# Rope table and padded rings moved into the per-layer work pool; split-product weight stages and product order rearranged; first two output tiles of each output projection accumulated in two parts

A Trainium2 kernel in Tile, reviewed for correctness before it was run.

## The reference

~~~python
import math
import jax, jax.numpy as jnp
from jax import lax
import numpy as np
D_MODEL = 1024
BATCH = 1
SEQ = 256
DEPTH = 2
DEC_BATCH = 1
DEC_SEQ = 256
PAST_LEN = 128
N_META = 16
GRID_W = 64
BLOCK = 128
PAD = BLOCK - N_META
RET_HEADS = 4
RET_QK_DIM = 128
RET_V_DIM = 256
ATT_HEADS = 8
ATT_KV_HEADS = 2
ATT_HEAD_DIM = 128
D_FF = ((8 * D_MODEL + 3 * 256 - 1) // (3 * 256)) * 256
ROPE_BASE = 10000.0
NORM_EPS = 1e-6
RET_QK_W = RET_HEADS * RET_QK_DIM
RET_V_W = RET_HEADS * RET_V_DIM
ATT_Q_W = ATT_HEADS * ATT_HEAD_DIM
ATT_KV_W = ATT_KV_HEADS * ATT_HEAD_DIM
IN_SPLITS = (RET_QK_W, RET_QK_W, RET_V_W, RET_V_W, ATT_Q_W, ATT_KV_W, ATT_KV_W, D_MODEL, D_MODEL)
IN_WIDTH = RET_QK_W * 2 + RET_V_W * 2 + ATT_Q_W + ATT_KV_W * 2 + D_MODEL * 2
kernel_name = "hybrid_retention_gqa_encoder"
def _rms(x, gain=None):
    xf = x.astype(jnp.float32)
    y = xf * lax.rsqrt(jnp.mean(xf * xf, axis=-1, keepdims=True) + NORM_EPS)
    if gain is not None:
        y = y * gain.astype(jnp.float32)
    return y.astype(x.dtype)
def _rope(x, ang):
    half = x.shape[-1] // 2
    x1, x2 = x[..., :half], x[..., half:]
    c = jnp.cos(ang)[:, None, :].astype(x.dtype)
    s = jnp.sin(ang)[:, None, :].astype(x.dtype)
    return jnp.concatenate([x1 * c - x2 * s, x1 * s + x2 * c], axis=-1)
def _axial_rope(x, row_ang, col_ang):
    half = x.shape[-1] // 2
    return jnp.concatenate([_rope(x[..., :half], row_ang), _rope(x[..., half:], col_ang)], axis=-1)
def _inter_scan(qc, kc, vc, log_g, reverse):
    idx = jnp.arange(BLOCK, dtype=jnp.float32)
    if reverse:
        q_pow, k_pow = BLOCK - idx, idx
    else:
        q_pow, k_pow = idx + 1.0, BLOCK - 1.0 - idx
    q_dec = jnp.exp(log_g[:, None] * q_pow)[None, :, :, None]
    k_dec = jnp.exp(log_g[:, None] * k_pow)[None, :, :, None]
    chunk_dec = jnp.exp(log_g * BLOCK)[None, :, None, None]
    def step(state, inp):
        qi, ki, vi = inp
        out = jnp.einsum('bhid,bhdv->bhiv', qi * q_dec, state)
        state = state * chunk_dec + jnp.einsum('bhjd,bhjv->bhdv', ki * k_dec, vi)
        return state, out
    init = jnp.zeros((qc.shape[1], qc.shape[2], qc.shape[-1], vc.shape[-1]), jnp.float32)
    _, out = lax.scan(step, init, (qc, kc, vc), reverse=reverse)
    return out
def _retention_bidir(q, k, v, gamma):
    b, Lp, h, _ = q.shape
    nc = Lp // BLOCK
    def chunks(t):
        return t.reshape(b, nc, BLOCK, h, t.shape[-1]).transpose(1, 0, 3, 2, 4)
    qc, kc, vc = chunks(q), chunks(k), chunks(v)
    log_f, log_b = jnp.log(gamma[0]), jnp.log(gamma[1])
    idx = jnp.arange(BLOCK, dtype=jnp.float32)
    rel = idx[:, None] - idx[None, :]
    d_f = jnp.where(rel >= 0, jnp.exp(log_f[:, None, None] * jnp.maximum(rel, 0.0)), 0.0)
    d_b = jnp.where(rel < 0, jnp.exp(log_b[:, None, None] * jnp.maximum(-rel, 0.0)), 0.0)
    scores = jnp.einsum('cbhid,cbhjd->cbhij', qc, kc) * (d_f + d_b)
    out = jnp.einsum('cbhij,cbhjv->cbhiv', scores, vc)
    out = out + _inter_scan(qc, kc, vc, log_f, False) + _inter_scan(qc, kc, vc, log_b, True)
    return out.transpose(1, 0, 3, 2, 4).reshape(b, Lp, h, v.shape[-1])
def _block_attention(q, k, v):
    b, Lq, H, d = q.shape
    grp = H // ATT_KV_HEADS
    qb = q.reshape(b, Lq // BLOCK, BLOCK, ATT_KV_HEADS, grp, d).transpose(1, 0, 3, 4, 2, 5)
    scale = d ** -0.5
    def one_block(qi):
        s = jnp.einsum('bkgid,bjkd->bkgij', qi, k).astype(jnp.float32) * scale
        p = jax.nn.softmax(s, axis=-1).astype(v.dtype)
        return jnp.einsum('bkgij,bjkd->bkgid', p, v)
    o = lax.map(one_block, qb)
    return o.transpose(1, 0, 4, 2, 3, 5).reshape(b, Lq, H * d)
def _mixer(h, w_in, ret_decay, q_gain, k_gain, w_ret_o, w_att_o, w_out, ret_ang, row_ang, col_ang):
    b, L, _ = h.shape
    split_idx = tuple(int(i) for i in np.cumsum(IN_SPLITS)[:-1])
    proj = h @ w_in
    rq, rk, rv, rg, aq, ak, av, gr, ga = jnp.split(proj, split_idx, axis=-1)
    pad = ((0, 0), (PAD, 0), (0, 0), (0, 0))
    rq = _rope(rq.reshape(b, L, RET_HEADS, RET_QK_DIM), ret_ang).astype(jnp.float32)
    rk = _rope(rk.reshape(b, L, RET_HEADS, RET_QK_DIM), ret_ang).astype(jnp.float32) * (RET_QK_DIM ** -0.5)
    rv = rv.reshape(b, L, RET_HEADS, RET_V_DIM).astype(jnp.float32)
    gamma = 1.0 - jnp.exp2(-ret_decay.astype(jnp.float32))
    ret = _retention_bidir(jnp.pad(rq, pad), jnp.pad(rk, pad), jnp.pad(rv, pad), gamma)[:, PAD:]
    ret = _rms(ret).reshape(b, L, RET_V_W).astype(h.dtype)
    ret = (ret * jax.nn.silu(rg)) @ w_ret_o
    aq = _axial_rope(_rms(aq.reshape(b, L, ATT_HEADS, ATT_HEAD_DIM), q_gain), row_ang, col_ang)
    ak = _axial_rope(_rms(ak.reshape(b, L, ATT_KV_HEADS, ATT_HEAD_DIM), k_gain), row_ang, col_ang)
    av = av.reshape(b, L, ATT_KV_HEADS, ATT_HEAD_DIM)
    att = _block_attention(jnp.pad(aq, pad), ak, av)[:, PAD:]
    att = att @ w_att_o
    merged = jax.nn.sigmoid(gr) * ret + jax.nn.sigmoid(ga) * att
    return merged @ w_out
def _swiglu(h, w_ffn_in, w_ffn_out):
    a, u = jnp.split(h @ w_ffn_in, 2, axis=-1)
    return (jax.nn.silu(a) * u) @ w_ffn_out
def _trunk(x, meta_tokens, norm_mix, w_in, ret_decay, q_norm, k_norm, w_ret_o, w_att_o, w_out,
           norm_ffn, w_ffn_in, w_ffn_out, norm_final):
    b, S, _ = x.shape
    rows = S // GRID_W
    L = N_META + S
    h = jnp.concatenate([jnp.broadcast_to(meta_tokens.astype(x.dtype)[None], (b, N_META, D_MODEL)), x], axis=1)
    ret_inv = ROPE_BASE ** (-jnp.linspace(0.0, 1.0, RET_QK_DIM // 2, dtype=jnp.float32))
    ret_ang = jnp.arange(L, dtype=jnp.float32)[:, None] * ret_inv[None, :]
    zeros = jnp.zeros((N_META,), jnp.float32)
    row_ids = jnp.concatenate([zeros, jnp.repeat(jnp.arange(rows, dtype=jnp.float32), GRID_W)])
    col_ids = jnp.concatenate([zeros, jnp.tile(jnp.arange(GRID_W, dtype=jnp.float32), rows)])
    ax_half = ATT_HEAD_DIM // 2
    ax_inv = ROPE_BASE ** (-jnp.arange(ax_half // 2, dtype=jnp.float32) * 2.0 / ax_half)
    row_ang = row_ids[:, None] * ax_inv[None, :]
    col_ang = col_ids[:, None] * ax_inv[None, :]
    for l in range(DEPTH):
        h = h + _mixer(_rms(h, norm_mix[l]), w_in[l], ret_decay[l], q_norm[l], k_norm[l],
                       w_ret_o[l], w_att_o[l], w_out[l], ret_ang, row_ang, col_ang)
        h = h + _swiglu(_rms(h, norm_ffn[l]), w_ffn_in[l], w_ffn_out[l])
    return _rms(h, norm_final)[:, N_META:]
def setup_inputs(seed: int = 0) -> dict:
    key = jax.random.key(seed)
    ks = jax.random.split(key, 20)
    nrm = jax.random.normal
    base_decay = 5.0 + jnp.arange(RET_HEADS, dtype=jnp.float32)
    return {
        'x_prompt': nrm(ks[0], (BATCH, SEQ, D_MODEL), jnp.float32),
        'x_sample': nrm(ks[1], (DEC_BATCH, DEC_SEQ, D_MODEL), jnp.float32),
        'meta_tokens': nrm(ks[2], (N_META, D_MODEL), jnp.float32),
        'norm_mix': 1.0 + 0.02 * nrm(ks[3], (DEPTH, D_MODEL), jnp.float32),
        'w_in': nrm(ks[4], (DEPTH, D_MODEL, IN_WIDTH), jnp.float32) * D_MODEL ** -0.5,
        'ret_decay': base_decay[None, None, :] + 0.1 * nrm(ks[5], (DEPTH, 2, RET_HEADS), jnp.float32),
        'q_norm': 1.0 + 0.02 * nrm(ks[6], (DEPTH, ATT_HEAD_DIM), jnp.float32),
        'k_norm': 1.0 + 0.02 * nrm(ks[7], (DEPTH, ATT_HEAD_DIM), jnp.float32),
        'w_ret_o': nrm(ks[8], (DEPTH, RET_V_W, D_MODEL), jnp.float32) * RET_V_W ** -0.5,
        'w_att_o': nrm(ks[9], (DEPTH, ATT_Q_W, D_MODEL), jnp.float32) * ATT_Q_W ** -0.5,
        'w_out': nrm(ks[10], (DEPTH, D_MODEL, D_MODEL), jnp.float32) * D_MODEL ** -0.5,
        'norm_ffn': 1.0 + 0.02 * nrm(ks[11], (DEPTH, D_MODEL), jnp.float32),
        'w_ffn_in': nrm(ks[12], (DEPTH, D_MODEL, 2 * D_FF), jnp.float32) * D_MODEL ** -0.5,
        'w_ffn_out': nrm(ks[13], (DEPTH, D_FF, D_MODEL), jnp.float32) * D_FF ** -0.5,
        'norm_final': 1.0 + 0.02 * nrm(ks[14], (D_MODEL,), jnp.float32),
    }
def reference(x_prompt, x_sample, meta_tokens, norm_mix, w_in, ret_decay, q_norm, k_norm, w_ret_o,
              w_att_o, w_out, norm_ffn, w_ffn_in, w_ffn_out, norm_final):
    y_prompt = _trunk(x_prompt, meta_tokens, norm_mix, w_in, ret_decay, q_norm, k_norm, w_ret_o,
                      w_att_o, w_out, norm_ffn, w_ffn_in, w_ffn_out, norm_final)
    y_sample = _trunk(x_sample, meta_tokens, norm_mix, w_in, ret_decay, q_norm, k_norm, w_ret_o,
                      w_att_o, w_out, norm_ffn, w_ffn_in, w_ffn_out, norm_final)
    return (y_prompt, y_sample)
_drawn_inputs = setup_inputs
def setup_inputs(seed=0):
    import zlib
    import numpy as np
    out = dict(_drawn_inputs(seed))
    spreads = {}
    factors = {'norm_mix': 2.756, 'q_norm': 8.0, 'k_norm': 8.0, 'norm_ffn': 2.759, 'norm_final': 2.874}
    for name, (base, spread) in spreads.items():
        noise = np.random.default_rng([zlib.crc32(name.encode()), seed]).standard_normal(out[name].shape)
        drawn = base * np.exp(spread * noise) if base else spread * noise
        out[name] = __import__('jax').numpy.asarray(drawn.astype(out[name].dtype))
    for name, factor in factors.items():
        out[name] = (out[name] * factor).astype(out[name].dtype)
    return out
~~~

## The kernel before

This version passed the check below.

Parts that the change does not touch are left out, as marked.

~~~python
import math
from contextlib import ExitStack
import numpy as np
import concourse.bass as bass
import concourse.tile as tile
from concourse import mybir
from concourse.masks import make_identity
F32 = mybir.dt.float32
F16 = mybir.dt.float16
I32 = mybir.dt.int32
F32R = mybir.dt.float32r
AF = mybir.ActivationFunctionType
ALU = mybir.AluOpType
AX = mybir.AxisListType
PSUM = bass.MemoryType.PSUM
DRAM = bass.MemoryType.DRAM
P = 128
D = 1024
KT = 8
S = 256
M = 16
N = S + M
PITCH = 288
DEPTH = 2
DFF = 2816
NF = DFF // P
EPS = 1e-6
QSC = 128.0 ** -0.5
GROUPS = ((0, 8), (8, 15), (15, 22))
DW = 16 + 128 + 272
BOTH, WARM, NSOLO = 2, 12, 4
NST, NK = 3, 4
NSQ, LN = (1, 2), 1
NWK = ((7, 0, 5), (4, 2, 4))
NAO = ((2, 0, 2), (2, 3, 0), (2, 0, 3), (2, 2, 0))
NW, AHEAD, NTMP, NTMPF, NLIN = 4, 2, ((8, 0), (4, 4)), ((4, 3), (4, 5)), 3
DV, DS, DT, DO, DR, DN = 2, 3, 3, 1, 5, 1
NPLAIN = 3
FQ = (((1, 1), (2, 1), (2, 3), (1, 2), (2, 1), (1, 1), (1, 1), (1, 1)),
      ((2,), (2,), (6,), (4,), (2,), (2,), (2,), (2,)))
W_IN = {}
# ... lines 42 to 44 left out
W_IN = {k: o for k, (o, _) in W_IN.items()}
NCST = (2 * DEPTH + 1) * KT + 2 * DEPTH + DEPTH * 8
KCH = ((16, 128, 0), (144, 128, 1))
def tables():
# ... lines 49 to 57 left out
    cols = np.concatenate([zeros, np.tile(np.arange(64, dtype=f), S // 64)])
# ... lines 59 to 72 left out
def hybrid_kernel(tc, ctx, a, y_dram):
    nc = tc.nc
    V, A, T, G = nc.vector, nc.scalar, nc.tensor, nc.gpsimd
    const = ctx.enter_context(tc.tile_pool(name="const", bufs=1))
    act = ctx.enter_context(tc.tile_pool(name="act", bufs=1))
    wts = ctx.enter_context(tc.tile_pool(name="wts", bufs=1))
    rows = ctx.enter_context(tc.tile_pool(name="rows", bufs=1))
    sml = ctx.enter_context(tc.tile_pool(name="sml", bufs=24))
    psl = ctx.enter_context(tc.tile_pool(name="psl", bufs=NLIN, space=PSUM))
    pss = ctx.enter_context(tc.tile_pool(name="pss", bufs=1, space=PSUM))
    psa = ctx.enter_context(tc.tile_pool(name="psa", bufs=6 - NLIN, space=PSUM))
    dpool = ctx.enter_context(tc.tile_pool(name="dpool", bufs=1, space=DRAM))
    def f32(t):
        return t.bitcast(F32)
    def lin(name="lin"):
        return psl.tile([P, 512], F32, tag="lin", name=name)
    def att(name="att"):
        return psa.tile([P, 512], F32, tag="att", name=name)
    def tmpt(name):
        return E["tmp"].tile([P, N], F32, tag="t", name=name, bufs=E["nt"][0])
    def small(name, w=1):
        return sml.tile([P, w], F32, tag="s", name=name)
    def grid(tag, dtype, pool=act, n=KT):
        t = pool.tile([P, n, 2, N if tag == "f" else PITCH], dtype, tag=tag, name=tag)
# ... lines 97 to 101 left out
    def scratch(name, s, c0):
        if s == BOTH:
            return E["tmp"].tile([P, 2, S], F32, tag="t2", name=name, bufs=E["nt"][1])
        return tmpt(name)[:, c0:]
    def tab(i, s, c0, q=slice(None)):
        if s == BOTH:
            t = rope[q, i, M:].unsqueeze(1)
            return t.to_broadcast([t.shape[0], 2, S])
        return rope[q, i, c0:]
    E = {"h": grid("f", F32)}
    def open_tmp(l, nt=NTMP):
        if "ct" in E:
            E["ct"].close()
        E["ct"], E["nt"] = ExitStack(), nt[l]
        E["tmp"] = E["ct"].enter_context(tc.tile_pool(name=f"tmp{l}{len(nt[l])}{nt is NTMP}", bufs=1))
    open_tmp(0)
    cst = const.tile([P, NCST + 44], F32, name="cst")
    rope = const.tile([P, 4, N], F32, name="rope")
    nc.scalar.dma_start(cst[:, :NCST], a["cst"])
    ident = const.tile([P, P], F32, name="ident")
    ones = const.tile([P, P], F32, name="ones")
    V.memset(ones, 1.0)
    make_identity(nc, ident)
    lnscb = const.tile([P, 1], F32, name="lnscb")
    V.memset(lnscb, math.log(QSC))
    ng = (2 * DEPTH + 1) * KT
    gains = cst[:, :ng].rearrange("p (g k) -> p g k", k=KT)
    qkg = cst[:, ng:ng + 2 * DEPTH]
    dec = cst[:, ng + 2 * DEPTH:NCST]
    v80s = [const.tile([80, P], F32R, name=f"v80_{i}") for i in range(5)]
    p80s = [const.tile([80, N], F32R, name=f"p80_{i}") for i in range(2)]
    pm80s = [const.tile([80, 64], F32R, name=f"pm80_{i}") for i in range(2)]
    for t in v80s + p80s + pm80s:
        G.memset(f32(t), 0.0)
    turn = {"v": 0, "p": 0, "m": 0}
    def nxt(kind, ring):
        turn[kind] += 1
        return ring[(turn[kind] - 1) % len(ring)]
    lg = const.tile([P, DEPTH * 8], F32, name="lg")
    def decays():
        A.activation(lg, dec, AF.Exp, scale=-math.log(2.0))
        V.tensor_scalar(lg, lg, -1.0, 1.0, ALU.mult, ALU.add)
        A.activation(lg, lg, AF.Ln)
    def unit_ap(key):
        l, kind, j = key
        if kind == "ao":
            return a["w_att_o"][l, j], KT
        if kind == "ro":
            return a["w_ret_o"][l, j], KT
        if kind == "wo":
            return a["w_out"][l, j], KT
        if kind == "fa":
            return a["w_ffn_in"][l, j], KT
        if kind == "fu":
            return a["w_ffn_in"][l, NF + j], KT
        if kind[:2] == "fo":
            f0, f1 = GROUPS[int(kind[2:])]
            return a["w_ffn_out"][l, j][:, f0:f1], f1 - f0
        return a["w_in"][l, W_IN[kind] + j], KT
    jobs, wready = [], {}
    def load(key):
        ap, kt = unit_ap(key)
        wh = wts.tile([P, KT, P], F32R, tag="wh", name="wh", bufs=NW)
        wl = wts.tile([P, KT, P], F32R, tag="wl", name="wl", bufs=NW)
        for k in range(0, kt, NK):
            n = min(NK, kt - k)
            st = wts.tile([P, NK, P], F32, tag="st", name="wst", bufs=NST)
            nc.sync.dma_start(st[:, :n], ap[:, k:k + n])
            A.copy(wh[:, k:k + n], st[:, :n])
            V.tensor_tensor(wl[:, k:k + n], st[:, :n], f32(wh)[:, k:k + n], ALU.subtract)
        wready[key] = (wh, wl, kt)
    def s_load(key):
        _, l, f, _ = key
        fa, fu = a["w_ffn_in"][l, f], a["w_ffn_in"][l, NF + f]
        c, v, d = s_tmp("wc"), s_tmp("wa"), wts.tile([P, NK, P], F32, tag="st", name="wst", bufs=NST)
        nc.sync.dma_start(c, fu)
        nc.gpsimd.dma_start(c[:, NK:], fu[:, :NK], accum_op=ALU.add)
        nc.gpsimd.dma_start(c[:, :NK], fa[:, :NK], accum_op=ALU.add)
        nc.sync.dma_start(v, fa)
        nc.sync.dma_start(d, fu[:, NK:])
        wready[l, f] = {"c": [c], "a": [v], "d": [d]}
    def s_tmp(name, tag="q", bufs=3):
        return E["wk"].tile([P, KT, P], F32, tag=tag, name=name, bufs=bufs)
    def s_hi(w, nm):
        pool, tg, n, bufs = {"a": (wts, "w", KT, NW), "b": (wts, "w", KT, NW),
                             "c": (E["wk"], "c", KT, 1), "d": (E["wk"], "d", NK, 1)}[nm]
        w[nm] += [pool.tile([P, n, P], F32R, tag=tg + x, name=tg + x, bufs=bufs) for x in "hl"]
        A.copy(w[nm][1], w[nm][0])
    def s_lo(w, nm):
        v, h, t = w[nm]
        V.tensor_tensor(t, v, f32(h), ALU.subtract)
        w[nm] = (h, t)
    def s_1(key):
        w = wready[key[1:3]]
        s_hi(w, "a")
        va, vb, vc = w["a"][0], s_tmp("wb", "wb", 1), w["c"][0]
        w["b"] = [vb]
        V.tensor_tensor(vb[:, :NK], va[:, :NK], vc[:, NK:], ALU.add)
        V.scalar_tensor_tensor(vb[:, NK:], va[:, NK:], -1.0, vb[:, :NK], ALU.mult, ALU.subtract)
    def s_2(key):
        w = wready[key[1:3]]
        s_hi(w, "b")
        s_lo(w, "a")
    def s_3(key):
        w = wready[key[1:3]]
        s_hi(w, "c")
        s_lo(w, "b")
    def s_4(key):
        w = wready[key[1:3]]
        s_hi(w, "d")
        s_lo(w, "c")
        s_lo(w, "d")
    pos = {}
    def plan():
        at_, last = 0.0, None
        for op in prog:
            key = op[0]
            if key is None or key in pos:
                continue
            pos[key] = at_
            if key[0] != "sp":
                jobs.append((at_ - AHEAD, load, key))
                at_ += 1
            else:
                if key[3] == 0:
                    lead = (2.5, 1, 0.75, 0.5, 0.25) if last[0] == "sp" else (3, 2, 2, 1, 1)
                    jobs.extend((at_ - d, fn, key) for d, fn in zip(lead, (s_load, s_1, s_2, s_3, s_4)))
                at_ += 0.25
            last = key
        jobs.sort(key=lambda j: j[0])
    def prefetch(p):
        while jobs and jobs[0][0] <= p:
            _, fn, key = jobs.pop(0)
            fn(key)
    def mm(ps, key, hi, lo, s, c0):
        wh, wl, kt = wready[key]
        out = of(ps, s, c0)
        for k in range(kt):
            T.matmul(out, wh[:, k], at(hi, s, k, c0), start=(k == 0), stop=False)
            T.matmul(out, wh[:, k], at(lo, s, k, c0), start=False, stop=False)
            T.matmul(out, wl[:, k], at(hi, s, k, c0), start=False, stop=(k == kt - 1))
    def split(dst_hi, dst_lo, src):
        A.copy(dst_hi, src)
        V.tensor_tensor(dst_lo, src, f32(dst_hi), ALU.subtract)
    def tanh(out, ps):
        A.activation(out, ps, AF.Tanh, scale=0.5)
    def mean_eps(x, ss, n):
        V.tensor_scalar(x, ss, 1.0 / n, EPS, ALU.mult, ALU.add)
    def rsqrt(ss, n, c=1.0, rows=P):
        x = small("rx", ss.shape[1])[:rows]
        mean_eps(x, ss, n)
        return newton(x, c)
    def newton(x, c):
        rows, m = x.shape
        r, w = (small(nm, m)[:rows] for nm in ("rr", "rw"))
        f = 0.375 * c
        V.tensor_scalar(r.bitcast(I32), x.bitcast(I32), -0.5, float(0x5F3759DF), ALU.mult, ALU.add)
        V.tensor_tensor(w, r, r, ALU.mult)
        V.scalar_tensor_tensor(w, w, -0.5 * f, x, ALU.mult, ALU.mult)
        V.scalar_tensor_tensor(r, w, 1.5 * f, r, ALU.add, ALU.mult)
        V.tensor_tensor(w, r, r, ALU.mult)
        V.scalar_tensor_tensor(w, w, 1.0 / (f * f), x, ALU.mult, ALU.mult)
# ... lines 264 to 266 left out
    def colsum(sqs, c0, n, c=1.0, out=None):
# ... lines 268 to 270 left out
        r = rows.tile([P, N], F32, tag="r", name="r", bufs=2) if out is None else out
        b = rows.tile([P, S + 32], F32, tag="rb", name="rb")
# ... lines 273 to 283 left out
    def norm_add(s, ht, c0, j, end=False):
        sq = scratch("sq", s, c0)
        A.activation(sq, ht, AF.Square)
        if j == 0:
            if s != 1:
                acc["t"] = rows.tile([P, 2, N], F32, tag="acc", name="acc")[:, :, c0:]
# ... lines 290 to 302 left out
    def norm_scale(s, sqs, c0):
        if s == 0:
            rt = rows.tile([P, 2, N], F32, tag="rn", name="rn")
# ... lines 306 to 315 left out
    prog, steps, slot = [], [], [0]
    def later(d, f, *args):
        steps.append((slot[0] + d, f, args))
    def due(upto):
# ... lines 320 to 325 left out
    def flush(kinds):
        while True:
# ... lines 328 to 331 left out
            f(*args)
    def L(key, s, post):
        prog.append((key, s, post))
    def do(f, *args):
        prog.append((None, f, args))
    def layer(l):
        first = l == 0
        q0 = 0 if first else M
        st = {}
        def m0(s, c0=0):
            return M if first and s else c0
        tx, to = (("x", "o"), ("o", "x"))[l]
        def open_att():
            E["nqk"], E["nqk2"], E["nv"] = NWK[l]
            if not first:
                E["c1"].close()
                open_tmp(l)
            E["xh"], E["xl"] = grid(tx + "h", F32R), grid(tx + "l", F32R)
            E["sg"] = grid("f", F32)
            E["cm"], E["c1"] = ExitStack(), ExitStack()
            mpp = E["cm"].enter_context(tc.tile_pool(name=f"mp{l}", bufs=1))
            E["mp"] = grid("mp", F32, pool=mpp)
            E["wk"] = E["c1"].enter_context(tc.tile_pool(name=f"wka{l}", bufs=1))
            E["rel"] = E["wk"].tile([P, 2, DW], F16, name="rel")
            nc.sync.dma_start(E["rel"], a["rel"])
        def qkt(name):
            return E["wk"].tile([P, 2, N], F32R, tag="qk", name=name, bufs=E["nqk"])
        def qkt2(name):
            return E["wk"].tile([P, 2, 2, S], F32R, tag="qk2", name=name, bufs=E["nqk2"])
        def rope_ret(p, s, c0):
            t, u = scratch("rt", s, c0), scratch("ru", s, c0)
            V.tensor_tensor(t, p, tab(0, s, c0), ALU.mult)
            for a0, b0 in ((0, 64), (64, 0)):
                V.tensor_tensor(u[a0:a0 + 64], p[b0:b0 + 64], tab(1, s, c0, slice(b0, b0 + 64)), ALU.mult)
            V.tensor_tensor(t, t, u, ALU.add)
            return t
        def rope_ax(p, gi, s, c0):
# ... lines 369 to 372 left out
            V.tensor_tensor(u, u, tab(3, s, c0), ALU.mult)
            V.tensor_tensor(t, t, u, ALU.add)
            return t
        def ret_qk(ps, kind, hr, s, c0):
            t = rope_ret(of(ps, s, c0), s, c0)
            if s == BOTH:
                q = qkt2(kind)
                split(q[:, 0], q[:, 1], t)
                for i in range(2):
# ... lines 382 to 386 left out
            if first:
                if s:
                    A.copy(q[:, :, :M], f32(st[kind, "meta"])[:, :, :M])
                else:
                    st[kind, "meta"] = q
            st[kind, s] = q
            if kind == "rq":
                later(DR, ret_s, s, hr)
        def val1(ps, key):
# ... lines 396 to 400 left out
        def val2(key):
            vt = st.pop(("vt", key))
            pt = att("vps")
            for c, w, i in KCH:
                T.transpose(pt[:, i * P:(i + 1) * P], vt[:, c:c + w], ident)
            v = E["wk"].tile([P, 2, 2, P], F32R, tag="v", name="v", bufs=E["nv"])
            split(v[:, 0], v[:, 1], pt[:, :2 * P].rearrange("p (c d) -> p c d", c=2))
            if first and key[2]:
                v80 = st.pop(("v80", key[:2]))
            else:
                T.transpose(pt[:M, 2 * P:3 * P], vt[:, :M], ident)
                v80 = nxt("v", v80s)
                mp = pt[:M, 2 * P:3 * P]
                A.copy(v80[0:16], mp)
                A.copy(v80[64:80], mp)
                V.tensor_tensor(v80[32:48], mp, f32(v80)[0:16], ALU.subtract)
                st["v80", key[:2]] = v80
            st["v", key] = (v, v80)
            if key[0] == "r" and key[1] % 2:
                later(DV, ret_o1, key[2], key[1] // 2)
        def pv(ps, v, v80, pt, p80, c0, c1, o=0):
            n = 0
            for i in range(2):
                for vi, pi in ((0, 0), (0, 1), (1, 0)):
                    T.matmul(ps[:, c0:c1], v[:, vi, i], pt[:, pi, i, c0 - o:c1 - o], start=(n == 0), stop=False)
                    n += 1
            T.matmul(ps[:, c0:c1], v80, p80[:, c0:c1], start=False, stop=True)
        def qk_mm(out, lq, c, w, r, r0, r1):
            T.matmul(out, lq[:, 0, c:c + w], r[:, 0, r0:r1], start=True, stop=False)
# ... lines 430 to 447 left out
        def att_q1(ps, s, hq):
# ... lines 449 to 459 left out
            else:
# ... lines 461 to 465 left out
                if c0 == 0:
                    if j == 0:
                        E["qm", g] = E["wk"].tile([P, 2, 64], F32R, tag="qm", name="qm", bufs=2)
                        E["sqm", g] = E["wk"].tile([P, 64], F32, tag="sqm", name="sqm")
# ... lines 470 to 488 left out
        def softmax(sc, m, rows, r):
            mx, nb, sm, rs = (small(nm, m)[:rows] for nm in ("mx", "nb", "sm", "rs"))
            V.tensor_reduce(mx, sc, AX.X, ALU.max)
            V.scalar_tensor_tensor(nb, mx, -1.0, r, ALU.mult, ALU.mult)
# ... lines 493 to 499 left out
            for i in range(m):
                V.tensor_scalar(ps[i][:rows], ps[i][:rows], rs[:, i:i + 1], None, ALU.mult)
            return ps
        def att_s(s, hq):
            q, r = st.pop(("q", s, hq)), st.pop(("qr", s, hq))
            sc = pss.tile([P, 2, 512], F32, tag="sc", name="sc")
            for i in range(2):
                qk_mm(sc[:, i, :N], q, i * P, P, st["k", hq // 4, s], 0, N)
            st["p", s, hq] = softmax(sc[:, :, :N], 2, P, r)
            later(DT, att_t, s, hq)
        def att_t(s, hq):
            ps = st.pop(("p", s, hq))
            pt = E["wk"].tile([P, 2, 2, N - q0], F32R, tag="pt", name="pt", bufs=2)
            p80 = nxt("p", p80s)
            tp = att("ptp")
            for c, w, i in KCH:
                for j in range(2):
                    o = i * S + j * P
                    T.transpose(tp[:, o:o + P], ps[j][:, c:c + w], ident)
            split(pt[:, 0, :, M - q0:], pt[:, 1, :, M - q0:], tp.rearrange("p (c q) -> p c q", c=2))
            tp = att("ptm")
            for j in range(2):
                T.transpose(tp[:M, j * P:(j + 1) * P], ps[j][:, :M], ident)
            A.copy(p80[0:16, M:], tp[:M, :S])
            A.copy(p80[32:48, M:], tp[:M, :S])
            V.tensor_tensor(p80[64:80, M:], tp[:M, :S], f32(p80)[0:16, M:], ALU.subtract)
            st["pt", s, hq] = (pt, p80)
            later(DO, att_o, s, hq)
        def att_o(s, hq):
            pt, p80 = st.pop(("pt", s, hq))
            po = att("po")
            pv(po, *st["v", ("a", hq // 4, s)], pt, p80, M, N, q0)
            split(E["oh"][s][:, hq, M:], E["ol"][s][:, hq, M:], po[:, M:N])
        def meta_s(s, g):
            if s == 0:
                ss = att("mss")
                T.matmul(ss[:64, 0:1], E["sqm", g], ones[:, :1], start=True, stop=True)
                st["mr", g] = rsqrt(ss[:64, 0:1], P, QSC, rows=64)
            r = st["mr", g]
            sc = pss.tile([P, 2, 512], F32, tag="sc", name="msc")[:64, :1, :N]
# ... lines 540 to 542 left out
        def meta_t(s, g):
            p = st.pop(("mp", s, g))
            tp = att("mtp")
            for c, w, i in KCH:
                T.transpose(tp[:, i * 64:(i + 1) * 64], p[:64, c:c + w], ident[:64, :64])
            T.transpose(tp[:M, 128:192], p[:64, :M], ident[:64, :64])
            ptm = E["wk"].tile([P, 2, 2, 64], F32R, tag="ptm", name="ptm", bufs=1)
            split(ptm[:, 0], ptm[:, 1], tp[:, :P].rearrange("p (c d) -> p c d", c=2))
            p80 = nxt("m", pm80s)
            A.copy(p80[0:16], tp[:M, 128:192])
            A.copy(p80[32:48], tp[:M, 128:192])
            V.tensor_tensor(p80[64:80], tp[:M, 128:192], f32(p80)[0:16], ALU.subtract)
            st["mpt", s, g] = (ptm, p80)
            later(DO, meta_o, s, g)
        def meta_o(s, g):
            ptm, p80 = st.pop(("mpt", s, g))
            po = att("mpo")
            pv(po, *st["v", ("a", g, s)], ptm, p80, 0, 64)
            for j in range(4):
                split(E["oh"][s][:, 4 * g + j, :M], E["ol"][s][:, 4 * g + j, :M], po[:, j * M:(j + 1) * M])
        def fin_rg(ps, s, j):
            c0 = m0(s, q0)
            p, t, u = of(ps, s, c0), scratch("gt", s, c0), at(E["sg"], s, j, c0)
            tanh(t, p)
            V.scalar_tensor_tensor(u, t, 1.0, p, ALU.add, ALU.mult)
            if first and s and j == KT - 1:
                G.tensor_copy(E["sg"][1][:, :, :M], E["sg"][0][:, :, :M])
        def fin_ga(ps, s, j):
# ... lines 571 to 576 left out
            tanh(at(E["mp"], s, j, c0), p)
            if first and s and j == KT - 1:
                G.tensor_copy(E["mp"][1][:, :, :M], E["mp"][0][:, :, :M])
        def fin_ao(ps, s, j):
            m = at(E["mp"], s, j, q0)
            V.scalar_tensor_tensor(m, m, 1.0, of(ps, s, q0), ALU.add, ALU.mult)
        def ret_d(hr):
            rel = E["rel"]
            dm = E["wk"].tile([P, DW], F32, tag="dm", name="dm")
            V.tensor_scalar(dm, rel[:, 1], lg[:, l * 8 + 4 + hr:l * 8 + 5 + hr], None, ALU.mult)
            V.scalar_tensor_tensor(dm, rel[:, 0], lg[:, l * 8 + hr:l * 8 + 1 + hr], dm, ALU.mult, ALU.add)
            A.activation(dm, dm, AF.Exp, bias=lnscb)
            st["dm", hr] = dm
        def ret_s(s, hr):
            q, k, dm = st.pop(("rq", s)), st.pop(("rk", s)), st["dm", hr]
            pt = E["wk"].tile([P, 2, 2, N - q0], F32R, tag="pt", name="rpt", bufs=2)
            p80 = nxt("p", p80s)
            for c, w, i in KCH:
                sc = att("rsc")
                qk_mm(sc[:, q0:N], k, c, w, q, 0, N - q0)
                t = tmpt("rs")
                b0 = 144 - c
                V.tensor_tensor(t[:, q0:], sc[:, q0:N], dm[:, b0 + q0:b0 + N], ALU.mult)
                split(pt[:, 0, i], pt[:, 1, i], t[:, q0:])
            sc = att("rsm")
            qk_mm(sc[:M, q0:N], k, 0, M, q, 0, N - q0)
            t = tmpt("rsmt")
            V.tensor_tensor(t[:M, q0:], sc[:M, q0:N], dm[:M, 144 + q0:144 + N], ALU.mult)
            A.copy(p80[0:16, q0:], t[:M, q0:])
            A.copy(p80[32:48, q0:], t[:M, q0:])
            V.tensor_tensor(p80[64:80, q0:], t[:M, q0:], f32(p80)[0:16, q0:], ALU.subtract)
            st["rpt", s] = (pt, p80)
        def ret_o1(s, hr):
            pt, p80 = st.pop(("rpt", s))
            sqs = []
            for i in range(2):
                po = att("rpo")
                pv(po, *st.pop(("v", ("r", 2 * hr + i, s))), pt, p80, q0, N, q0)
                g = E["sg"][s][:, 2 * hr + i, q0:]
                sqs.append(tmpt("rsq")[:, q0:])
# ... lines 617 to 632 left out
        def close_ret():
            E["c1"].close()
            E["c1"] = E["cm"].enter_context(ExitStack())
            wk = E["c1"].enter_context(tc.tile_pool(name=f"wkm{l}", bufs=1))
# ... lines 637 to 656 left out
        def fin_wo(ps, s, j):
            hh = at(E["h"], s, j, q0)
            V.scalar_tensor_tensor(hh, of(ps, s, q0), 0.5, hh, ALU.mult, ALU.add)
            norm_add(s, hh, q0, j)
            if j == KT - 1:
                later(LN, norm_scale, s, acc.pop(s), q0)
                for k in range(0, KT, 2):
                    later(LN + 1 + k // 4, norm_x, s, k)
# ... lines 665 to 667 left out
        def open_ffn():
# ... lines 669 to 671 left out
            E["wk"] = E["c1"].enter_context(tc.tile_pool(name=f"wkf{l}", bufs=1))
            w = N - q0
            E["T"] = [[E["wk"].tile([P, NK, w], F32R, name=f"T{i}{x}") for x in "hl"] for i in range(3)]
        def open_group(gi):
            n = GROUPS[gi][1] - GROUPS[gi][0]
            E["g", gi] = grid("oh", F32R, n=n), grid("ol", F32R, n=n)
        def norm_x(s, k):
            if s and k % NK == 0:
                E["xn", k // NK] = E["wk"].tile([P, NK, N - q0], F32, tag="q", name="xn", bufs=3)
            for i in (k, k + 1):
                t = E["xn", k // NK][:, i % NK] if s else tmpt("xn")[:, q0:]
                V.scalar_tensor_tensor(t, E["h"][s][:, i, q0:], gains[:, DEPTH + l, i:i + 1],
                                       E["r"][s][:, q0:], ALU.mult, ALU.mult)
                if s == 0:
                    split(E["uh"][0][:, i, q0:], E["ul"][0][:, i, q0:], t)
            if s:
                t = E["xn", k // NK][:, k % NK:k % NK + 2]
                split(E["uh"][1][:, k:k + 2, q0:], E["ul"][1][:, k:k + 2, q0:], t)
        def mix(i):
            b12, b22 = E["xn", 0], E["xn", 1]
            h0, l0 = f32(E["uh"][0]), f32(E["ul"][0])
            if i == 0:
                st["T1"] = t = E["wk"].tile([P, NK, N - q0], F32, tag="wb", name="t1", bufs=1)
                V.tensor_tensor(t, b12, h0[:, :NK, q0:], ALU.subtract)
                V.tensor_tensor(t, t, l0[:, :NK, q0:], ALU.subtract)
                V.tensor_tensor(b12, b12, b22, ALU.subtract)
                V.tensor_tensor(b22, b22, t, ALU.subtract)
                split(*E["T"][0], b12)
            elif i == 1:
                split(*E["T"][1], b22)
            elif i == 2:
                V.tensor_tensor(b22, h0[:, NK:, q0:], b22, ALU.subtract)
                V.tensor_tensor(b22, b22, l0[:, NK:, q0:], ALU.add)
                split(*E["T"][2], b22)
            else:
                split(E["uh"][1][:, :NK, q0:], E["ul"][1][:, :NK, q0:], st.pop("T1"))
        def two(name, n=2):
            if n == 2:
                return E["tmp"].tile([P, 2, N - q0], F32, tag="t2", name=name, bufs=E["nt"][1])
            return E["tmp"].tile([P, n, N - q0], F32, tag="t4", name=name, bufs=1)
        def product(f, i):
            w = wready[l, f]
            X = lambda s, half: [E["u" + x][s][:, half * NK:(half + 1) * NK, q0:] for x in "hl"]
            nm, half, (xh, xl) = (("a", 0, X(0, 0)), ("b", 0, E["T"][1]), ("c", 1, X(1, 0)), ("c", 0, E["T"][0]),
                                  ("a", 1, X(0, 1)), ("b", 1, X(1, 1)), ("d", 0, E["T"][2]))[i]
            if i == 5:
                st["p34"] = pss.tile([P, 2, 512], F32, tag="sc", name="p34")[:, :, :N - q0]
            ps = (att if i % 2 else lin)("sp")[:, :N - q0] if i < 5 else st["p34"][:, i - 5]
            wh, wl = w[nm]
            for k in range(NK):
                o = half * NK + k
                T.matmul(ps, wh[:, o], xh[:, k], start=k == 0, stop=False)
                T.matmul(ps, wh[:, o], xl[:, k], start=False, stop=False)
                T.matmul(ps, wl[:, o], xh[:, k], start=False, stop=k == NK - 1)
            if i == 0:
                st["tu"] = two("tu")
                A.copy(st["tu"][:, 0], ps)
                return
            t1, u2 = st["tu"][:, 0], st["tu"][:, 1]
            if i == 1:
                V.tensor_tensor(u2, ps, t1, ALU.subtract)
            elif i == 2:
                st["p5"] = ps
            elif i == 3:
                st["yw"], st["c"], p5 = two("yw"), two("c", 4), st.pop("p5")
                y, v = st["yw"][:, 0], st["yw"][:, 1]
                V.tensor_tensor(v, ps, u2, ALU.add)
                V.tensor_tensor(y, p5, u2, ALU.add)
                V.scalar_tensor_tensor(st["c"][:, 3], v, -1.0, p5, ALU.mult, ALU.subtract)
            elif i == 4:
                V.tensor_tensor(st["c"][:, 0], ps, t1, ALU.add)
                st["v"] = two("v")
                tanh(st["v"][:, 0], st["c"][:, 0])
            elif i == 6:
                c, v = st["c"], st["v"]
                V.tensor_tensor(c[:, 1:3], st["p34"], st["yw"], ALU.add)
                A.activation(v[:, 1], c[:, 1], AF.Tanh, scale=-0.5)
                V.scalar_tensor_tensor(v, v, 1.0, c[:, :2], ALU.add, ALU.mult)
                V.tensor_tensor(v, v, c[:, 2:], ALU.mult)
                s_out(BOTH if q0 else 3, f, v)
        def s_out(s, f, t):
            gi = next(i for i, (f0, f1) in enumerate(GROUPS) if f0 <= f < f1)
            gh, gl = E["g", gi]
            c0 = q0 if s < 2 else 0
            split(gh[s][:, f - GROUPS[gi][0], ..., c0:], gl[s][:, f - GROUPS[gi][0], ..., c0:], t)
        def fin_fa(ps, s, f):
            st["fa", s, f] = t = scratch("fa", s, q0)
            tanh(t, of(ps, s, q0))
            V.scalar_tensor_tensor(t, t, 1.0, of(ps, s, q0), ALU.add, ALU.mult)
        def fin_fu(pu, s, f):
            t = st.pop(("fa", s, f))
            V.tensor_tensor(t, t, of(pu, s, q0), ALU.mult)
            s_out(s, f, t)
        def fin_fo(ps, s, j, last):
            hh = at(E["h"], s, j, q0)
            V.scalar_tensor_tensor(hh, of(ps, s, q0), 0.5, hh, ALU.mult, ALU.add)
            if not last:
                return
            if l < DEPTH - 1:
# ... lines 771 to 774 left out
            if j == KT - 1:
# ... lines 776 to 778 left out
                if s == 0:
                    E["hd"] = dpool.tile([2, P, KT, S], F32, name="hd")
                nc.gpsimd.dma_start(E["hd"][s], E["h"][s][:, :, M:])
                later(LN, norm_scale, s, acc.pop(s), q0)
        X = lambda: (E["xh"], E["xl"])
        O = lambda: (E["oh"], E["ol"])
        MM = lambda: (E["mh"], E["ml"])
        def U(kind, j, s, rhs, c0, post, *args, bank=lin):
            L((l, kind, j), s, (rhs, c0, post, args, bank))
        pair = (0, 1) if first else (BOTH,)
        fillers = []
        for kind, rhs, post in (("rg", X, fin_rg), ("ga", X, fin_ga), ("ao", O, fin_ao)):
            for j in range(KT):
                if kind == "ga" and j < NSOLO:
                    continue
                for s in pair:
                    fillers.append((kind, j, s, rhs, q0 if kind == "ao" else m0(s, q0), post, s, j))
        def F(n):
            while n > 0 and fillers:
                f = fillers.pop(0)
                U(*f)
                n -= len(pair) % 2 + 1
        def open_first():
            E["scaled"] = True
# ... lines 803 to 826 left out
        UX = lambda: (E["uh"], E["ul"])
# ... lines 828 to 886 left out
                do(load_h)
            for s in pair:
                for j in (i, i + 1):
                    U("ro", j, s, O, q0, fin_ro, s, j)
        def out(kind, rhs, post, *args):
            for js, ss in (((0, 1), pair), ((2, 3), pair), ((4, 5, 6, 7), range(2))):
                for s in ss:
                    for j in js:
                        U(kind, j, s, rhs, q0, post, s, j, *args)
        do(open_u, "x")
        do(open_group, 0)
        out("wo", MM, fin_wo)
        do(open_ffn)
        for gi, (f0, f1) in enumerate(GROUPS):
            if gi:
# ... lines 902 to 904 left out
            blocks = [(fs[:2], range(2))] + [([f], pair) for f in fs[2:n]] if n else []
            for b, ss in blocks:
                for s in ss:
                    for f in b:
                        U("fa", f, s, UX, q0, fin_fa, s, f)
                        U("fu", f, s, UX, q0, fin_fu, s, f, bank=att)
            if n:
                do(mix, 3)
            for f in fs[n:]:
                for i in range(7):
                    L(("sp", l, f, i), None, (product, f, i))
            if gi == 2:
                do(open_u, "x")
            out(f"fo{gi}", (lambda gi: lambda: E["g", gi])(gi), fin_fo, gi == 2)
    def final(s):
        norm_scale(s, acc.pop(s), M)
        for k in range(0, KT, 2):
            later(k // 2 if s == 0 else 0, final_out, s, k)
    def final_out(s, k):
        y = E["h"][s][:, k:k + 2, M:]
        V.tensor_tensor(y, y, E["r"][s][:, M:].unsqueeze(1).to_broadcast([P, 2, S]), ALU.mult)
        q = nc.sync if k % 4 else nc.scalar
        q.dma_start(y_dram[s, :, k:k + 2], y)
    for l in range(DEPTH):
        layer(l)
    do(due, 1 << 30)
    do(lambda: (E["c1"].close(), E["ct"].close()))
    plan()
    ps = att("warm")
    for i in range(WARM):
        T.matmul(ps[:, :P], ones, ones, start=True, stop=True)
    prefetch(-2)
    for k in range(0, KT, 2):
        nc.sync.dma_start(E["h"][0][:, k:k + 2], a["x"][0, :, k:k + 2])
    prefetch(-1)
    nc.sync.dma_start(rope, a["rope"])
    for k in range(0, KT, 4):
        nc.sync.dma_start(E["h"][1][:, k:k + 4], a["x"][1, :, k:k + 4])
    for key, f, rest in prog:
        if key is None:
            f(*rest)
            continue
        prefetch(pos[key])
        if key[0] == "sp":
            rest[0](*rest[1:])
            slot[0] += 0.5
        else:
            rhs, c0, post, args, bank = rest
            hi, lo = rhs()
            ps = bank(key[1])
            mm(ps, key, hi, lo, f, c0)
            slot[0] += 2 if f == BOTH else 1
            post(ps, *args)
        due(slot[0])
    due(1 << 30)
def kernel(**inputs):
    import concourse.bacc as bacc
# ... lines 962 to 966 left out
    def cols(g):
        return g.reshape(-1, KT, P).transpose(2, 0, 1)
    rope, rel = tables()
    x = np.stack([np.concatenate([v["meta_tokens"], v[n][0]]) for n in ("x_prompt", "x_sample")])
    host = {
        "x": x.reshape(2, N, KT, P).transpose(0, 3, 2, 1),
        "cst": np.concatenate([
            np.concatenate([cols(v["norm_mix"]), cols(v["norm_ffn"]), cols(v["norm_final"])], axis=1).reshape(P, -1),
            np.stack([v["q_norm"], v["k_norm"]], axis=1).reshape(2 * DEPTH, P).T,
            np.broadcast_to(v["ret_decay"].reshape(1, DEPTH * 8), (P, DEPTH * 8))], axis=1),
        "rope": rope,
        "rel": rel,
    }
# ... lines 980 to 983 left out
    for name, arr in host.items():
        arrays["in_" + name] = np.ascontiguousarray(arr)
        aps[name] = nc.dram_tensor("in_" + name, arr.shape, mybir.dt.from_np(arr.dtype), kind="ExternalInput").ap()
    y_dram = nc.dram_tensor("out_y", (2, P, KT, S), F32, kind="ExternalOutput").ap()
# ... lines 988 to 993 left out
~~~

## The change

The rope table and the 80-row rings are needed only while attention and retention run. They move from the constant pool into that phase's work pool and are reloaded and rezeroed per layer, which frees SBUF in the feed-forward phase for a fourth `q` buffer and a second `d` pair. Weight preparation is then staged earlier, in the order c, a, b, d, and most seven-product blocks start with the two `c` products to match. The first output tiles of `wo` and `fo` run all but their last k tile for both sequences before finishing, so that TensorE need not stall on the last produced k slice.

~~~diff
--- before.py
+++ after.py
@@ -104,20 +104,19 @@
             return E["tmp"].tile([P, 2, S], F32, tag="t2", name=name, bufs=E["nt"][1])
         return tmpt(name)[:, c0:]
     def tab(i, s, c0, q=slice(None)):
         if s == BOTH:
-            t = rope[q, i, M:].unsqueeze(1)
+            t = E["rope"][q, i, M:].unsqueeze(1)
             return t.to_broadcast([t.shape[0], 2, S])
-        return rope[q, i, c0:]
+        return E["rope"][q, i, c0:]
     E = {"h": grid("f", F32)}
     def open_tmp(l, nt=NTMP):
         if "ct" in E:
             E["ct"].close()
         E["ct"], E["nt"] = ExitStack(), nt[l]
         E["tmp"] = E["ct"].enter_context(tc.tile_pool(name=f"tmp{l}{len(nt[l])}{nt is NTMP}", bufs=1))
     open_tmp(0)
-    cst = const.tile([P, NCST + 44], F32, name="cst")
-    rope = const.tile([P, 4, N], F32, name="rope")
+    cst = const.tile([P, NCST + 76], F32, name="cst")
     nc.scalar.dma_start(cst[:, :NCST], a["cst"])
     ident = const.tile([P, P], F32, name="ident")
     ones = const.tile([P, P], F32, name="ones")
     V.memset(ones, 1.0)
@@ -127,17 +126,20 @@
     ng = (2 * DEPTH + 1) * KT
     gains = cst[:, :ng].rearrange("p (g k) -> p g k", k=KT)
     qkg = cst[:, ng:ng + 2 * DEPTH]
     dec = cst[:, ng + 2 * DEPTH:NCST]
-    v80s = [const.tile([80, P], F32R, name=f"v80_{i}") for i in range(5)]
-    p80s = [const.tile([80, N], F32R, name=f"p80_{i}") for i in range(2)]
-    pm80s = [const.tile([80, 64], F32R, name=f"pm80_{i}") for i in range(2)]
-    for t in v80s + p80s + pm80s:
-        G.memset(f32(t), 0.0)
     turn = {"v": 0, "p": 0, "m": 0}
-    def nxt(kind, ring):
+    def open_rings():
+        wk = E["wk"]
+        E["rope"] = wk.tile([P, 4, N], F32, name="rope")
+        E["v"] = [wk.tile([80, P], F32R, name=f"v80_{i}") for i in range(5)]
+        E["p"] = [wk.tile([80, N], F32R, name=f"p80_{i}") for i in range(2)]
+        E["m"] = [wk.tile([80, 64], F32R, name=f"pm80_{i}") for i in range(2)]
+        for t in E["v"] + E["p"] + E["m"]:
+            G.memset(f32(t), 0.0)
+    def nxt(kind):
         turn[kind] += 1
-        return ring[(turn[kind] - 1) % len(ring)]
+        return E[kind][(turn[kind] - 1) % len(E[kind])]
     lg = const.tile([P, DEPTH * 8], F32, name="lg")
     def decays():
         A.activation(lg, dec, AF.Exp, scale=-math.log(2.0))
         V.tensor_scalar(lg, lg, -1.0, 1.0, ALU.mult, ALU.add)
@@ -179,38 +181,38 @@
         nc.gpsimd.dma_start(c[:, :NK], fa[:, :NK], accum_op=ALU.add)
         nc.sync.dma_start(v, fa)
         nc.sync.dma_start(d, fu[:, NK:])
         wready[l, f] = {"c": [c], "a": [v], "d": [d]}
-    def s_tmp(name, tag="q", bufs=3):
+    def s_tmp(name, tag="q", bufs=4):
         return E["wk"].tile([P, KT, P], F32, tag=tag, name=name, bufs=bufs)
     def s_hi(w, nm):
         pool, tg, n, bufs = {"a": (wts, "w", KT, NW), "b": (wts, "w", KT, NW),
-                             "c": (E["wk"], "c", KT, 1), "d": (E["wk"], "d", NK, 1)}[nm]
+                             "c": (E["wk"], "c", KT, 1), "d": (E["wk"], "d", NK, 2)}[nm]
         w[nm] += [pool.tile([P, n, P], F32R, tag=tg + x, name=tg + x, bufs=bufs) for x in "hl"]
         A.copy(w[nm][1], w[nm][0])
     def s_lo(w, nm):
         v, h, t = w[nm]
         V.tensor_tensor(t, v, f32(h), ALU.subtract)
         w[nm] = (h, t)
     def s_1(key):
         w = wready[key[1:3]]
-        s_hi(w, "a")
         va, vb, vc = w["a"][0], s_tmp("wb", "wb", 1), w["c"][0]
         w["b"] = [vb]
         V.tensor_tensor(vb[:, :NK], va[:, :NK], vc[:, NK:], ALU.add)
         V.scalar_tensor_tensor(vb[:, NK:], va[:, NK:], -1.0, vb[:, :NK], ALU.mult, ALU.subtract)
+        s_hi(w, "c")
     def s_2(key):
         w = wready[key[1:3]]
-        s_hi(w, "b")
-        s_lo(w, "a")
+        s_lo(w, "c")
+        s_hi(w, "a")
     def s_3(key):
         w = wready[key[1:3]]
-        s_hi(w, "c")
-        s_lo(w, "b")
+        s_lo(w, "a")
+        s_hi(w, "b")
     def s_4(key):
         w = wready[key[1:3]]
+        s_lo(w, "b")
         s_hi(w, "d")
-        s_lo(w, "c")
         s_lo(w, "d")
     pos = {}
     def plan():
         at_, last = 0.0, None
@@ -223,21 +225,21 @@
                 jobs.append((at_ - AHEAD, load, key))
                 at_ += 1
             else:
                 if key[3] == 0:
-                    lead = (2.5, 1, 0.75, 0.5, 0.25) if last[0] == "sp" else (3, 2, 2, 1, 1)
+                    lead = (2.75, 1.25, 1, 0.75, 0.5) if last[0] == "sp" else (3, 2, 2, 1, 1)
                     jobs.extend((at_ - d, fn, key) for d, fn in zip(lead, (s_load, s_1, s_2, s_3, s_4)))
                 at_ += 0.25
             last = key
         jobs.sort(key=lambda j: j[0])
     def prefetch(p):
         while jobs and jobs[0][0] <= p:
             _, fn, key = jobs.pop(0)
             fn(key)
-    def mm(ps, key, hi, lo, s, c0):
+    def mm(ps, key, hi, lo, s, c0, part=None):
         wh, wl, kt = wready[key]
         out = of(ps, s, c0)
-        for k in range(kt):
+        for k in range(kt)[slice(None) if part is None else slice(-1) if part == 0 else slice(-1, None)]:
             T.matmul(out, wh[:, k], at(hi, s, k, c0), start=(k == 0), stop=False)
             T.matmul(out, wh[:, k], at(lo, s, k, c0), start=False, stop=False)
             T.matmul(out, wl[:, k], at(hi, s, k, c0), start=False, stop=(k == kt - 1))
     def split(dst_hi, dst_lo, src):
@@ -352,9 +354,11 @@
             mpp = E["cm"].enter_context(tc.tile_pool(name=f"mp{l}", bufs=1))
             E["mp"] = grid("mp", F32, pool=mpp)
             E["wk"] = E["c1"].enter_context(tc.tile_pool(name=f"wka{l}", bufs=1))
             E["rel"] = E["wk"].tile([P, 2, DW], F16, name="rel")
-            nc.sync.dma_start(E["rel"], a["rel"])
+            open_rings()
+            for t, src in ((E["rope"], a["rope"]), (E["rel"], a["rel"])):
+                (nc.sync if first else nc.gpsimd).dma_start(t, src)
         def qkt(name):
             return E["wk"].tile([P, 2, N], F32R, tag="qk", name=name, bufs=E["nqk"])
         def qkt2(name):
             return E["wk"].tile([P, 2, 2, S], F32R, tag="qk2", name=name, bufs=E["nqk2"])
@@ -408,9 +412,9 @@
             if first and key[2]:
                 v80 = st.pop(("v80", key[:2]))
             else:
                 T.transpose(pt[:M, 2 * P:3 * P], vt[:, :M], ident)
-                v80 = nxt("v", v80s)
+                v80 = nxt("v")
                 mp = pt[:M, 2 * P:3 * P]
                 A.copy(v80[0:16], mp)
                 A.copy(v80[64:80], mp)
                 V.tensor_tensor(v80[32:48], mp, f32(v80)[0:16], ALU.subtract)
@@ -509,9 +513,9 @@
             later(DT, att_t, s, hq)
         def att_t(s, hq):
             ps = st.pop(("p", s, hq))
             pt = E["wk"].tile([P, 2, 2, N - q0], F32R, tag="pt", name="pt", bufs=2)
-            p80 = nxt("p", p80s)
+            p80 = nxt("p")
             tp = att("ptp")
             for c, w, i in KCH:
                 for j in range(2):
                     o = i * S + j * P
@@ -547,9 +551,9 @@
                 T.transpose(tp[:, i * 64:(i + 1) * 64], p[:64, c:c + w], ident[:64, :64])
             T.transpose(tp[:M, 128:192], p[:64, :M], ident[:64, :64])
             ptm = E["wk"].tile([P, 2, 2, 64], F32R, tag="ptm", name="ptm", bufs=1)
             split(ptm[:, 0], ptm[:, 1], tp[:, :P].rearrange("p (c d) -> p c d", c=2))
-            p80 = nxt("m", pm80s)
+            p80 = nxt("m")
             A.copy(p80[0:16], tp[:M, 128:192])
             A.copy(p80[32:48], tp[:M, 128:192])
             V.tensor_tensor(p80[64:80], tp[:M, 128:192], f32(p80)[0:16], ALU.subtract)
             st["mpt", s, g] = (ptm, p80)
@@ -589,9 +593,9 @@
             st["dm", hr] = dm
         def ret_s(s, hr):
             q, k, dm = st.pop(("rq", s)), st.pop(("rk", s)), st["dm", hr]
             pt = E["wk"].tile([P, 2, 2, N - q0], F32R, tag="pt", name="rpt", bufs=2)
-            p80 = nxt("p", p80s)
+            p80 = nxt("p")
             for c, w, i in KCH:
                 sc = att("rsc")
                 qk_mm(sc[:, q0:N], k, c, w, q, 0, N - q0)
                 t = tmpt("rs")
@@ -676,9 +680,9 @@
             n = GROUPS[gi][1] - GROUPS[gi][0]
             E["g", gi] = grid("oh", F32R, n=n), grid("ol", F32R, n=n)
         def norm_x(s, k):
             if s and k % NK == 0:
-                E["xn", k // NK] = E["wk"].tile([P, NK, N - q0], F32, tag="q", name="xn", bufs=3)
+                E["xn", k // NK] = E["wk"].tile([P, NK, N - q0], F32, tag="q", name="xn", bufs=4)
             for i in (k, k + 1):
                 t = E["xn", k // NK][:, i % NK] if s else tmpt("xn")[:, q0:]
                 V.scalar_tensor_tensor(t, E["h"][s][:, i, q0:], gains[:, DEPTH + l, i:i + 1],
                                        E["r"][s][:, q0:], ALU.mult, ALU.mult)
@@ -708,9 +712,9 @@
         def two(name, n=2):
             if n == 2:
                 return E["tmp"].tile([P, 2, N - q0], F32, tag="t2", name=name, bufs=E["nt"][1])
             return E["tmp"].tile([P, n, N - q0], F32, tag="t4", name=name, bufs=1)
-        def product(f, i):
+        def product(f, i, wait):
             w = wready[l, f]
             X = lambda s, half: [E["u" + x][s][:, half * NK:(half + 1) * NK, q0:] for x in "hl"]
             nm, half, (xh, xl) = (("a", 0, X(0, 0)), ("b", 0, E["T"][1]), ("c", 1, X(1, 0)), ("c", 0, E["T"][0]),
                                   ("a", 1, X(0, 1)), ("b", 1, X(1, 1)), ("d", 0, E["T"][2]))[i]
@@ -726,20 +730,20 @@
             if i == 0:
                 st["tu"] = two("tu")
                 A.copy(st["tu"][:, 0], ps)
                 return
-            t1, u2 = st["tu"][:, 0], st["tu"][:, 1]
+            if i in (2, 3):
+                st["p", i] = ps
             if i == 1:
-                V.tensor_tensor(u2, ps, t1, ALU.subtract)
-            elif i == 2:
-                st["p5"] = ps
-            elif i == 3:
-                st["yw"], st["c"], p5 = two("yw"), two("c", 4), st.pop("p5")
+                V.tensor_tensor(st["tu"][:, 1], ps, st["tu"][:, 0], ALU.subtract)
+            if i == (1 if wait else 3):
+                st["yw"], st["c"], p5, u2 = two("yw"), two("c", 4), st["p", 2], st["tu"][:, 1]
                 y, v = st["yw"][:, 0], st["yw"][:, 1]
-                V.tensor_tensor(v, ps, u2, ALU.add)
+                V.tensor_tensor(v, st["p", 3], u2, ALU.add)
                 V.tensor_tensor(y, p5, u2, ALU.add)
                 V.scalar_tensor_tensor(st["c"][:, 3], v, -1.0, p5, ALU.mult, ALU.subtract)
             elif i == 4:
+                t1 = st["tu"][:, 0]
                 V.tensor_tensor(st["c"][:, 0], ps, t1, ALU.add)
                 st["v"] = two("v")
                 tanh(st["v"][:, 0], st["c"][:, 0])
             elif i == 6:
@@ -782,10 +786,10 @@
                 later(LN, norm_scale, s, acc.pop(s), q0)
         X = lambda: (E["xh"], E["xl"])
         O = lambda: (E["oh"], E["ol"])
         MM = lambda: (E["mh"], E["ml"])
-        def U(kind, j, s, rhs, c0, post, *args, bank=lin):
-            L((l, kind, j), s, (rhs, c0, post, args, bank))
+        def U(kind, j, s, rhs, c0, post, *args, bank=lin, part=None):
+            L((l, kind, j), s, (rhs, c0, post, args, bank, part))
         pair = (0, 1) if first else (BOTH,)
         fillers = []
         for kind, rhs, post in (("rg", X, fin_rg), ("ga", X, fin_ga), ("ao", O, fin_ao)):
             for j in range(KT):
@@ -889,11 +893,13 @@
                 for j in (i, i + 1):
                     U("ro", j, s, O, q0, fin_ro, s, j)
         def out(kind, rhs, post, *args):
             for js, ss in (((0, 1), pair), ((2, 3), pair), ((4, 5, 6, 7), range(2))):
-                for s in ss:
-                    for j in js:
-                        U(kind, j, s, rhs, q0, post, s, j, *args)
+                for part in (0, 1) if js[0] == 0 else (None,):
+                    for s in ss:
+                        for j in js:
+                            bank = att if (s, j) == (1, 1) and part == 0 else lin
+                            U(kind, j, s, rhs, q0, post, s, j, *args, bank=bank, part=part)
         do(open_u, "x")
         do(open_group, 0)
         out("wo", MM, fin_wo)
         do(open_ffn)
@@ -910,10 +916,11 @@
                         U("fu", f, s, UX, q0, fin_fu, s, f, bank=att)
             if n:
                 do(mix, 3)
             for f in fs[n:]:
-                for i in range(7):
-                    L(("sp", l, f, i), None, (product, f, i))
+                wait = f > n
+                for n_, i in enumerate((2, 3, 0, 1, 4, 5, 6) if wait else range(7)):
+                    L(("sp", l, f, n_), None, (product, f, i, wait))
             if gi == 2:
                 do(open_u, "x")
             out(f"fo{gi}", (lambda gi: lambda: E["g", gi])(gi), fin_fo, gi == 2)
     def final(s):
@@ -929,16 +936,16 @@
         layer(l)
     do(due, 1 << 30)
     do(lambda: (E["c1"].close(), E["ct"].close()))
     plan()
+    held = {}
     ps = att("warm")
     for i in range(WARM):
         T.matmul(ps[:, :P], ones, ones, start=True, stop=True)
     prefetch(-2)
     for k in range(0, KT, 2):
         nc.sync.dma_start(E["h"][0][:, k:k + 2], a["x"][0, :, k:k + 2])
     prefetch(-1)
-    nc.sync.dma_start(rope, a["rope"])
     for k in range(0, KT, 4):
         nc.sync.dma_start(E["h"][1][:, k:k + 4], a["x"][1, :, k:k + 4])
     for key, f, rest in prog:
         if key is None:
@@ -948,12 +955,15 @@
         if key[0] == "sp":
             rest[0](*rest[1:])
             slot[0] += 0.5
         else:
-            rhs, c0, post, args, bank = rest
+            rhs, c0, post, args, bank, part = rest
             hi, lo = rhs()
-            ps = bank(key[1])
-            mm(ps, key, hi, lo, f, c0)
+            ps = held.pop((key, f)) if part == 1 else bank(key[1])
+            mm(ps, key, hi, lo, f, c0, part)
+            if part == 0:
+                held[key, f] = ps
+                continue
             slot[0] += 2 if f == BOTH else 1
             post(ps, *args)
         due(slot[0])
     due(1 << 30)
~~~

## The check

The check is the build for the chip, then a run in the instruction-level simulator with its race detector on. The run must end, and the outputs must be finite and agree with the reference within bounds. The ways it can end:

A. it passes
B. a data race: two accesses to the same memory (SBUF, PSUM or DRAM) that nothing orders, a PSUM bank conflict among them
C. a semaphore race: a wait that different increments can meet, or an increment or clear that is not ordered with a wait and can change what the wait sees
D. deadlock or hang: instructions wait on each other for ever, whether the build finds the cycle, the simulator stops, or the run times out
E. NaN or inf turns up in an output or on the way
F. wrong values: finite, but they differ from the reference by more than the check allows
G. a read of memory that was never written or still holds another tile's data, or an access out of bounds
H. the build refuses the kernel: no space, an operand or instruction that the hardware rules do not allow, or a check of the builder such as low-precision accumulation
I. the chip stops the program with an error

## The review, before the run

**Space.** The move takes out rope 4·272·4 = 4352 B, five `v80` 2560 B, two `p80` 2176 B and two `pm80` 512 B, 9600 B in all. `cst` grows by 128 B. In the feed-forward pool, `q` gains one slot (at most 4352 B) and `dh`/`dl` gain one each (4096 B), 8448 B in all, so that phase shrinks by about 1 KiB. The attention phase carries the same tiles plus 128 B. By the visible tiles its peak lies about 4 KiB under the old feed-forward peak, which fitted. Hidden tiles make this an estimate.

**Rings and rope lifetime.** `open_rings()` runs after `E["wk"]` is set, and both DMAs are issued before any `tab` read. `p80` is consumed with `pt`, and `v80` with `v`; those tiles already lived in this pool, so `close_ret` was already safe for them. `G.memset(f32(t), 0.0)` runs again for the layer-1 tiles, so rows 16–31 and 48–63 are zero there too. No visible key collides with `E["v"]`, `E["p"]` or `E["m"]`.

**Split accumulation.** `slice(-1)` gives k = 0..kt-2 and `slice(-1, None)` gives k = kt-1. The start and stop flags still fall on the first and last k. In layer 0 four groups are open at once: (0,0), (0,1) and (1,0) in the three `lin` banks, and (1,1) in `att` by `(s, j) == (1, 1) and part == 0`. Each tile is a whole bank, so no start flag clears another group's written-bits (the Trainium skill, "PSUM — Partial Sum Buffer"). Layer 1 opens two. `held` is keyed by key and sequence and popped once.

Part 0 skips `slot` and `due`, so sequence 1 now reads its operand before two slots elapse. For `fo`, `s_out` writes directly in the post, before the read. `fin_ro` is hidden, but the visible delays belong to attention, retention and norm steps. Posts keep their old order, so `norm_add` is unaffected.

**Weight slots.** Take a steady block at T with products c, c, a, b, a, b, d at T..T+1.5.
- The next block's stages fall at T+0.5, T+0.75, T+1 and T+1.25.
- `ch` (one slot) is rewritten at T+0.5, after its last reader at T+0.25.
- `a'` and `b'` take the third and fourth `wh` slots.
- `dh'` at T+1.25 overlaps the old `d`, read at T+1.5; `bufs=2` covers it.
- `q` holds c, v, c', v' = 4. Jobs at T-1 sort stably, with `s_2` before the next `s_load`.
- `st` holds at most two `d` tiles in steady state, of three.

**Least trusted place.** The first block, f = 3, has `wait` false and reads `c` at T+0.5 and T+0.75. `s_1` for f = 4 is traced at T+0.5, so its `ch` write waits for matmuls traced later. Those matmuls need `ch3`/`cl3`, `T[0]`, `mix(3)` output and PSUM banks freed by earlier posts. None depends on `ch4`, `cl4` or `vb4`, so there is no cycle. The earlier version already had this pattern: `s_hi` of `a` waited for the second pass over `fo4`. `c4` and `v4` now reuse the `xn` slots; the mixes that free them need nothing queued behind those DMAs.

**Product arithmetic.** With `wait`, products 2 and 3 sit in one `lin` and one `att` bank until product 1. Then `u2`, `y`, `v` and `c[3]` come from the same formulas, and each VectorE instruction has one PSUM input. `tu`, `yw` and `v` fit three `t2` slots in the old first-write order. Without `wait`, the block runs at i = 3 as before. `st["p", 2]` cannot collide with the three-element `st["p", s, hq]`.

**Stages and tuples.** At `product` time every `w[nm]` is already an (h, t) pair: c by T-1, a by T-0.75, b and d by T-0.5. `U` and the main loop agree on six elements.

**Chances.** A 82%, B 1%, C 1%, D 5%, E 1%, F 3%, G 2%, H 4%, I 1%.

Forecast: A

## The result

The version passed the check. It also gave the right result on a Trainium2 chip.

## Why

The run ended, the race detector raised nothing, and the outputs agreed. So the tiles fit, and no read of unwritten or foreign bytes was reported. The readings below come from the code; no variant with a part left out is shown.

**Rings and rope.** Apart from the memset, the lines printed write `v80` only at rows 0–15, 32–47 and 64–79, and `p80` likewise. `T.matmul(ps[:, c0:c1], v80, p80[:, c0:c1], start=False, stop=True)` contracts all 80 rows, so rows 16–31 and 48–63 must add nothing, which their zeros ensure. Each layer now takes new tiles from a new pool, and `open_rings()` repeats `G.memset(f32(t), 0.0)` for all nine. Had the memset stayed a one-time step at start-up, layer 1 would contract over rows of the new tiles into which nothing had been written (not run). The rope DMA sits in `open_att`, which also opens the pool; the line that calls `open_att` is left out, and the pass shows that the `tab` readers found the table loaded. `turn` runs on across layers, which is harmless because it is taken modulo the ring length.

**Split accumulation.** `slice(-1)` and `slice(-1, None)` divide `range(kt)` without overlap or gap. `start=(k == 0)` therefore falls in part 0 and `stop=(k == kt - 1)` in part 1. In layer 0 four sums are open together: three in `lin` and one in `att`, by `(s, j) == (1, 1) and part == 0`. Every tile is 512 fp32 columns, one whole bank, so no start flag clears another sum's written-bits. Throughout part 0 the loop executes `continue`, so no `due` step asks for a bank before the first part-1 post; after that post `due` runs again while the other sums are still open.

With `lin` for all four, the fourth sum's first matmul would stand earlier in the code than the post that frees the first `lin` bank. It would wait for that later post. Whether reordering resolves this or the build reports a deadlock is not run.

The two weights of a split pair stay live over both parts. While they do, `AHEAD` of 2 brings in the next two, so `fo` tiles 0 to 3 fill the four `wh` slots exactly. The fifth load comes at the third tile's position, after the pair's posts.

**Product order.** With `wait`, products 2 and 3 are held in one `lin` and one `att` bank until product 1. Products 0 and 1 use one more of each, within three and three. `if i == (1 if wait else 3)` runs after `u2` is written, so `v`, `y` and `c[3]` use the same operands as before. Had that test stayed at 3, the reordered block would have combined with no current `u2` (not run).

**Weight stages.** For a block at T the next block begins at T+1.75.
- Its `s_load` falls at T-1, when `q` holds at most c, v, c', v': four, equal to `bufs=4`.
- Its `ch` is rewritten at T+0.5, after the last c product at T+0.25.
- Its `d` pair is written at T+1.25 while the old pair is read at T+1.5; two slots keep the write from waiting for a later reader.

**The first block.** If `n` is 3, as `NPLAIN` suggests, f = 3 keeps the old order and reads c at T+0.5 and T+0.75. The `ch` copy for f = 4 comes earlier in the code, at T+0.5, and waits for those two later products. They need operands prepared earlier and banks freed by earlier posts, none of which depends on the new `ch`. The build found no deadlock, which agrees.

**Not settled.** `fin_ro`, `open_ffn`'s first lines and the placing of `mix(0)` to `mix(2)` are left out. The pass shows that they are compatible, not by which line. Nothing shown measures the time saved or the SBUF left.

## On a chip

The result states that this version also gave the right values on a Trainium2 chip, so for the inputs that were run the values are right there too; a right result does not show that every timing is safe, and speed is not shown. `s_load` uses accumulating DMAs, unchanged here; the Trainium skill ("DMA: Bandwidth & Descriptors") says that another access of the same bytes must be kept apart from such a DMA by a wait on the earlier DMA's completion semaphore, and the kernel leaves those waits to Tile.

## The review in hindsight

The forecast was right. Two steps decided it. One was the bank count: "(0,0), (0,1) and (1,0) in the three `lin` banks, and (1,1) in `att`". The other was the question, asked of the f = 3 block, whether the products that release `ch` need anything queued behind its rewrite: "None depends on `ch4`, `cl4` or `vb4`, so there is no cycle."

The space argument was rightly marked as an estimate, since tiles are left out; the build settled it. The operand order for `wo` was likewise left to a hidden line, and the run closed it.

There is one real gap. The weight slots were counted only for the seven-product blocks. The split pair also holds two `wh`/`wl` slots across both parts while `prefetch` brings in the next two. `AHEAD` of 2 and `NW` of 4 show that this fits exactly, with none to spare. In layer 0 the older loop already held the same two weights over both sequences; in layer 1 it used each of them in a single pass, so the longer hold there is new, and the count belonged in the review.

## What to carry to other kernels

When a constant tile moves into a pool that is reopened, check that every byte its readers touch, padding rows included, is written again for each new tile. When an accumulation is cut into parts, count the open sums against banks, and the operand slots held across the gap against the prefetch distance. When stages are reordered against their consumers, place each slot's rewrite and last reader on one time line; where the rewrite comes first in the code, follow what the late reader needs and make sure that none of it is queued behind the rewrite.
